# Convolution module, eight recurrent-gate heads and two gated FFNs with norms

A Trainium2 kernel in raw Bass, and a series of changes to it. Each change is traced through the code, then its result is given.

The kernel keeps the activations of 1024 prompt tokens and 8 streams of 16 in `X` and passes them through a convolution module, an FFN, eight recurrent heads (`F`, `Q`, `V`, `G`) and a second FFN. SP streams weight units into `WRAW`, gpsimd's `split` cuts each into `WH` and `WL`, and PE multiplies these with the high and low parts of the activations, `XH` and `XL`. Results land in PSUM: numbered tiles alternate between two sets of three banks, and the heads' smaller tiles have two `small` places, laid over the second set and over the norm banks `MB`. ACT takes squares, roots and activations, DVE applies `RSTD`, residual adds and gates, and gpsimd also sums squares into `ACC` for the FFN, head and final norms over `X`. Counting semaphores order the engines, among them `w_split`, `ps_full` and `ps_free`, `a_full` and `a_free`, `s_full` and `s_free`, `sq_rdy` and `sq_add`, `mb_full` and `mb_free`.

## The inputs

The reference program's inputs, by name, type and shape:

~~~text
x_prompt: float32 [1, 1024, 1024]
x_sample: float32 [8, 16, 1024]
cache_conv: float32 [1, 8, 30, 1024]
state_hgrn: float32 [1, 8, 8, 128, 128]
cache_ffn: float32 [2, 8, 2, 5632]
norm_mix_w: float32 [2, 1024]
norm_ffn_w: float32 [2, 1024]
norm_final_w: float32 [1024]
cv_w_pw1: float32 [1, 1024, 2048]
cv_b_pw1: float32 [1, 2048]
cv_w_dw: float32 [1, 31, 1024]
cv_b_dw: float32 [1, 1024]
cv_ln_g: float32 [1, 1024]
cv_ln_b: float32 [1, 1024]
cv_w_pw2: float32 [1, 1024, 1024]
cv_b_pw2: float32 [1, 1024]
hg_w_in: float32 [1, 1024, 4096]
hg_lb_logits: float32 [1, 1024]
hg_norm_w: float32 [1, 1024]
hg_w_o: float32 [1, 1024, 1024]
ff_w_up: float32 [2, 1024, 5632]
ff_b_up: float32 [2, 5632]
ff_w_dw: float32 [2, 3, 5632]
ff_b_dw: float32 [2, 5632]
ff_w_down: float32 [2, 2816, 1024]
ff_b_down: float32 [2, 1024]
~~~

## The kernel

This version passes the check below. Parts that the changes do not touch are left out, as marked.

~~~python
from contextlib import ExitStack
import concourse.bass as bass
from concourse import mybir
ALU = mybir.AluOpType
ACT = mybir.ActivationFunctionType
F32 = mybir.dt.float32
F32R = mybir.dt.float32r
U8 = mybir.dt.uint8
P = 128
D = 1024
SEQ = 1024
NB, NS = 8, 16
T = SEQ + NB * NS
KD = D // P
CONV_K = 31
PE_TAPS = 9
HIST = CONV_K - 1
FF = 2816
FT = FF // P
FGROUPS = FT // 2
HEADS = 8
EPS = 1e-6
NCH = 3
CW = T // NCH
LAST_PROMPT = SEQ - 2 * CW
TCH = T // P
PCH = SEQ // P
FFN_UNITS = 2 * FT + FT
FFN_TAIL = 6 * (FGROUPS - 2) + 5
FFN_STORED = [*range(FFN_TAIL), *(FFN_TAIL + x for x in (2, 3, 4, 0, 1, 5, 6))]
FFN_TILES = 2 * FT + FGROUPS * KD
HG_BIGS = 4 * HEADS
# ... lines 33 to 35 left out
U_HG = U_F0 + FFN_UNITS
U_WO = U_HG + HG_BIGS
U_F1 = U_WO + KD
UNITS = U_F1 + FFN_UNITS
T_PW1 = 0
T_LN = T_PW1 + 3 * KD
T_PW2 = T_LN + 2
T_F0 = T_PW2 + KD
T_HG = T_F0 + FFN_TILES
T_F1 = T_HG + KD
TILES = T_F1 + FFN_TILES
M_N0, M_F0, M_HG = 0, 3, 6
M_F1 = M_HG + 3
M_FIN = M_F1 + 3
P_N0, P_LN, P_F0, P_HG, P_WO, P_F1 = (KD * n for n in range(6))
Q_N0, Q_F0, Q_HG, Q_F1, Q_FIN = (KD * n for n in range(5))
(C_MIX0, C_MIX1, C_FFN0, C_FFN1, C_FIN, C_BA, C_BG, C_BDW, C_LNG, C_LNB, C_BPW2, C_BD0, C_BD1,
 C_LB, C_HGN) = range(15)
NPAR = 15
FW0, FW1, FW2, FBU, FBD = range(5)
LEVELS = 8
STREAM_LEVELS = 5
# ... lines 58 to 61 left out
BIGS = [("F", 0), ("Q", 0), ("V", 0)]
# ... lines 63 to 71 left out
SMALLS = []
# ... lines 73 to 75 left out
    SMALLS += [(_n, _h) for _n in ("KT", "DS", "NS", "O")]
SMALLS += [("SUM", HEADS - 1), ("RB", HEADS - 1)]
def big_no(what, h):
    return BIGS.index((what, h))
def small_no(what, h):
    return SMALLS.index((what, h))
NARROW = ("SUM", "L5", "L7", "NS")
def small_place(what):
    return 1 if what in NARROW else 0
def small_rank(what, h):
    return len([n for n, _ in SMALLS[:small_no(what, h)] if small_place(n) == small_place(what)])
def raw_count(u):
    twice = len([v for v in range(U_WO, min(u, U_F1 - 1) + 1) if v % 2 == u % 2])
    return 16 * (u // 2 + 1 + twice)
class Count:
    def __init__(self, sem):
        self.sem, self.n, self.i, self.per = sem, 0, 0, 0
    def inc(self, ins):
        self.n += 1
        return ins.then_inc(self.sem, 1)
# ... lines 96 to 99 left out
    def leave(self, times):
        assert self.n - self.start == self.per, (self.n - self.start, self.per)
        self.n = self.start + self.per * times
        self.i = self.per = 0
def build(nc, d_w, d_x, d_par, d_taps, d_ffp, d_fhist, d_chist, d_state, d_const, d_mask,
          o_y, o_convp, o_convs, o_hgp, o_hgs, o_ffn):
    with ExitStack() as ctx:
        def sb(name, shape, dt=F32):
            return ctx.enter_context(nc.sbuf_tensor(name, shape, dt))
        def sem(name):
            return ctx.enter_context(nc.semaphore(name))
        X = sb("X", [P, KD, T])
        XH = sb("XH", [P, KD, T], F32R)
        XL = sb("XL", [P, KD, T], F32R)
        WRAW = sb("WRAW", [P, 2, 1024])
        WH = sb("WH", [P, 2, 1024], F32R)
        WL = sb("WL", [P, 2, 1024], F32R)
        RSTD = sb("RSTD", [P, T])
        PAR = sb("PAR", [P, NPAR, KD])
        CONST = sb("CONST", [P, 2 * P + NB])
        IDENT = CONST[:, 0:P]
        ONES = CONST[:, P:2 * P]
        ROWM = CONST[:, 2 * P:2 * P + NB]
        SMALL = sb("SMALL", [P, 2 + 2 * KD + TCH])
        EPSC = SMALL[:, 0:1]
        LB = SMALL[:, 1:1 + KD]
        OMLB = SMALL[:, 1 + KD:1 + 2 * KD]
        R9 = SMALL[:, 1 + 2 * KD:1 + 2 * KD + TCH]
        PAD = SMALL[:, 1 + 2 * KD + TCH:]
        ARENA_F, FFN_F = 13056, 8448
        with nc.sbuf_tensor("HGA", [P, ARENA_F + 4 * T], F32) as HGA:
            pass
        with nc.sbuf_tensor("FFN_ARENA", [P, FFN_F], F32), \
                nc.sbuf_tensor("GH2", [P, 2, T], F32R) as GH2, nc.sbuf_tensor("GL2", [P, 2, T], F32R) as GL2:
            pass
        ARENA = sb("ARENA", [P, ARENA_F])
        GH = sb("GH", [P, 2, T], F32R)
        GL = sb("GL", [P, 2, T], F32R)
# ... lines 138 to 149 left out
        GW = HIST + SEQ + NB * (HIST + NS)
        GLU = cut(KD, GW)
        TAPS = cut(CONV_K, KD)
        DIAG = cut(PE_TAPS, P)
        at[0] = 0
        EXT = 2 + SEQ + NB * (2 + NS)
        CE = EXT - 2
        SQ = cut(2, T)
        ACC = cut(T)
        at[0] = 0
        U = cut(2, EXT)
        C = cut(2, EXT)
        GT = cut(T)
        FHIST = cut(2 * FT, 2 * NB)
        UOUT = cut(2 * FT, 2 + 2 * NB)
        FFP = cut(2 * FT, 5)
        NEGB = cut(2 * FT)
        CB = cut(2 * FT)
        assert at[0] <= FFN_F and FFN_F + 4 * T <= ARENA_F, at[0]
        at[0] = 0
        QFS = [cut(T, of=HGA) for _ in range(2)]
        KRS = [cut(T, of=HGA) for _ in range(2)]
        FG = cut(T, of=HGA)
        TOT = cut(T, of=HGA)
        GATE = cut(T, of=HGA)
        VF_FLAT = cut(T, of=HGA)
        VF = VF_FLAT.rearrange("p (c t) -> p c t", c=TCH)
        VT = cut(TCH, P, of=HGA)
        KT = cut(TCH, P, of=HGA)
        SC = cut(TCH, P, of=HGA)
        OSQ = cut(TCH, P, of=HGA)
        SIN = cut(NB, P, of=HGA)
        ST = cut(PCH, P, of=HGA)
        VM = cut(NB, P, of=HGA)
        MASK = cut(LEVELS * P // 4, of=HGA).bitcast(U8).rearrange("p (l c) -> p l c", l=LEVELS)
        XKEPT = nc.dram_tensor("x_kept", [KD, P, T], F32, kind="Internal").ap()
        BANKS = ctx.enter_context(nc.psum_tensor("BANKS", [P, 8, 512], F32))
        PS, MB = BANKS[:, 0:2 * NCH, :], BANKS[:, 2 * NCH:8, :]
        SMALL_AT = (NCH * 512, 2 * NCH * 512)
        FLAT = BANKS.rearrange("p b w -> p (b w)")
        def ps(n):
            return PS[:, (n % 2) * NCH:(n % 2 + 1) * NCH, 0:CW]
        def ps_bank(n, c):
            return PS[:, (n % 2) * NCH + c, 0:CW]
        def pieces(v):
            return v.rearrange("p (c w) -> p c w", c=NCH)
        def big_place(what, h):
            p = 1 if (what, h) == ("Q", 0) else 0
            return PS[:, p * NCH:(p + 1) * NCH, 0:CW]
        def small(what):
            p = small_place(what)
            return FLAT[:, SMALL_AT[p]:SMALL_AT[p] + (SEQ if p else T)]
        def chunk(what, c):
            return small(what)[:, c * P:(c + 1) * P]
        def ps_prompt(n):
            return (PS[:, (n % 2) * NCH:(n % 2) * NCH + 2, 0:CW], ps_bank(n, 2)[:, 0:LAST_PROMPT])
        def ps_streams(n):
            return ps_bank(n, 2)[:, LAST_PROMPT:CW].rearrange("p (b s) -> p b s", b=NB)
# ... lines 208 to 241 left out
        ca_done = sem("ca_done")
        silu_done = sem("silu_done")
        g_rdy = sem("g_rdy")
        g_hi = sem("g_hi")
        g_lo = sem("g_lo")
        a_full, a_free = sem("a_full"), sem("a_free")
        s_full, s_free = sem("s_full"), [sem("s_free0"), sem("s_free1")]
        kept, o_rdy = sem("kept"), sem("o_rdy")
        f_sig = sem("f_sig")
        gate_silu = sem("gate_silu")
        vm_rdy = sem("vm_rdy")
        kq = sem("kq")
        osq_rdy = sem("osq_rdy")
        dg_rdy = sem("dg_rdy")
        y_rdy = sem("y_rdy")
        def third(k):
            return slice(k * CW, (k + 1) * CW)
        def lin(i, per, c):
            return i * per + c if per else c
        def full(eng, n, i=0, per=0):
            eng.wait_ge(ps_full, lin(i, per, n + 1))
        def emptied(eng, n, i=0, per=0):
            eng.wait_ge(ps_free[n % 2], lin(i, per // 2, n // 2 + 1))
        def full_small(eng, what, h):
            eng.wait_ge(s_full, small_no(what, h) + 1)
        def emptied_small(eng, what, h):
            eng.wait_ge(s_free[small_place(what)], small_rank(what, h) + 1)
        def full_big(eng, what, h):
            eng.wait_ge(a_full, big_no(what, h) + 1)
        def emptied_big(eng, what, h):
            eng.wait_ge(a_free, big_no(what, h) + 1)
        def unit_tile(u):
            def ffn(x, t0):
                if x == 0:
                    return t0
                j, k = divmod(x - 1, 6)
                if x >= FFN_TAIL:
                    t, k = t0 + 1 + 12 * (FGROUPS - 2) + 4, x - FFN_TAIL
                    return t + (k if k < 3 else 3 + 3 + 4 * (k - 3))
                return t0 + 1 + 12 * j + (k if k < 4 else 4 + 3 + 4 * (k - 4))
# ... lines 282 to 293 left out
        def _(sp):
            def load(u, s):
                sp.dma_start(WRAW[:, s, :], d_w[u]).then_inc(raw_ld[s], 16)
            sp.dma_start(X[:, 0, :], d_x[0]).then_inc(x_in[0], 16)
            load(0, 0)
            for m in range(1, KD):
                sp.dma_start(X[:, m, :], d_x[m]).then_inc(x_in[m], 16)
            load(1, 1)
            def stretch(first, last):
                with sp.Fori(first // 2, last // 2) as i:
                    for s in range(2):
                        sp.wait_ge(w_split, i * 2 + (s - 1))
                        sp.dma_start(WRAW[:, s, :], d_w[bass.ds(i * 2 + s, 1), :, :].rearrange("a p c -> (a p) c")
                                     ).then_inc(raw_ld[s], 16)
            def ffn_end(u0):
                for x in range(FFN_TAIL - 1, FFN_UNITS):
                    sp.wait_ge(w_split, u0 + x - 1)
                    sp.dma_start(WRAW[:, (u0 + x) % 2, :], d_w[u0 + FFN_STORED[x]]).then_inc(raw_ld[(u0 + x) % 2], 16)
            stretch(2, U_F0 + FFN_TAIL - 1)
            ffn_end(U_F0)
            for a, big in enumerate(BIGS):
                u = U_HG + a
                sp.wait_ge(w_split, u - 1)
                sp.dma_start(WRAW[:, u % 2, :], d_w[STORED[big]]).then_inc(raw_ld[u % 2], 16)
            for m in range(KD):
                u, cols = U_WO + m, slice(m * P, (m + 1) * P)
                sp.wait_ge(w_split, u - 1)
                of_heads = WRAW[:, u % 2, :].rearrange("p (h c) -> p h c", h=HEADS)
                sp.dma_start(of_heads[:, 0:HEADS - 1, :],
                             d_w[W_OF_HEAD0:W_OF_HEAD0 + W_STEP * (HEADS - 2) + 1:W_STEP, :, cols]
                             .rearrange("h p c -> p h c")).then_inc(raw_ld[u % 2], 16)
                sp.dma_start(of_heads[:, HEADS - 1, :], d_w[U_F1 - 1, :, cols]).then_inc(raw_ld[u % 2], 16)
            stretch(U_F1, U_F1 + FFN_TAIL - 1)
            ffn_end(U_F1)
        @block.gpsimd
        def _(pool):
            def split(u, i=0, per=0, used=None):
                s = u % 2
                pool.wait_ge(raw_ld[s], lin(i, 8 * per, raw_count(u)))
                if U_HG <= u - 2 < U_WO:
                    pool.wait_ge(a_full, u - 2 - U_HG + 1)
                elif used is None and u >= 2:
                    used = (unit_tile(u - 2) + 1, 0)
                if used is not None:
                    pool.wait_ge(ps_full, lin(i, used[1], used[0]))
                one = WRAW[:, s, 0:1]
                nc.gpsimd.tensor_tensor(PAD, one, one, ALU.mult)
                nc.gpsimd.tensor_copy(WH[:, s, :], WRAW[:, s, :]).then_inc(w_hi, 1)
                pool.wait_ge(w_hi, lin(i, per, u + 1))
                nc.gpsimd.tensor_tensor(WL[:, s, :], WRAW[:, s, :], WH[:, s, :].bitcast(F32),
                                        ALU.subtract).then_inc(w_split, 1)
            def squares(q0):
                for m in range(KD):
                    square(q0, m)
            def square(q0, m):
                pool.wait_ge(sq_rdy, q0 + m + 1)
                if m == 0:
                    nc.gpsimd.tensor_copy(ACC, SQ[:, 0, :]).then_inc(sq_add, 1)
                else:
                    pool.wait_ge(sq_add, q0 + m)
                    nc.gpsimd.tensor_tensor(ACC, ACC, SQ[:, m % 2, :], ALU.add).then_inc(sq_add, 1)
            def loop(first, times, u, per_u, per_t):
                with pool.Fori(first, times) as i:
# ... lines 357 to 361 left out
            def ffn(u0):
                for u in range(u0 + 2, u0 + 7):
                    split(u)
                loop(1, FGROUPS - 1, u0 + 1, 6, 12)
                for u in range(u0 + 1 + 6 * (FGROUPS - 1), u0 + FFN_UNITS):
                    split(u)
# ... lines 368 to 377 left out
                split(U_PW2 + 2 + m)
                square(Q_F0, m)
            square(Q_F0, KD - 1)
            split(U_F0 + 1)
            ffn(U_F0)
            split(U_HG)
            squares(Q_HG)
            split(U_HG + 1)
            for u in range(U_HG + 2, U_F1):
                split(u)
            split(U_F1)
            squares(Q_F1)
            split(U_F1 + 1)
            ffn(U_F1)
            squares(Q_FIN)
        @block.tensor
        def _(pe):
            def free_slot(n, i=0, per=0):
                if per or n >= 2:
                    pe.wait_ge(ps_free[n % 2], lin(i, per // 2, n // 2))
            def product(n, parts, lows=None, hand_over=False, between=None):
                last = len(parts) - 1
                for k, (wh, wl, xh, xl) in enumerate(parts):
# ... lines 401 to 411 left out
                return ins
            def big(n, u, i=0, per_n=0, per_u=0, lows=None, hand_over=False, between=None):
                pe.wait_ge(w_split, lin(i, per_u, u + 1))
                free_slot(n, i, per_n)
                s = u % 2
                parts = [(WH[:, s, k * P:(k + 1) * P], WL[:, s, k * P:(k + 1) * P],
                          XH[:, k, :], XL[:, k, :]) for k in range(KD)]
                product(n, parts, lows, hand_over, between).then_inc(ps_full, 1)
            def stats(m0, q0):
                pe.wait_ge(sq_add, q0 + KD)
                for c in range(NCH):
                    if m0 + c >= 2:
                        pe.wait_ge(mb_free, m0 + c - 1)
                    nc.tensor.matmul(MB[:, (m0 + c) % 2, 0:CW], ONES, ACC[:, third(c)],
                                     start=True, stop=True).then_inc(mb_full, 1)
            def ffn(t0, u0, m0, q0, p0, g0):
                def down(n, u, j, per_n, per_u, gates, per_g, gh=GH, gl=GL):
                    pe.wait_ge(g_lo, lin(j, per_g, gates))
                    for m in range(KD):
                        v = u + m // 4
                        if m % 4 == 0:
                            pe.wait_ge(w_split, lin(j, per_u, v + 1))
                        free_slot(n + m, j, per_n)
                        a = (m % 4) * 2 * P
                        product(n + m, [(WH[:, v % 2, a + k * P:a + (k + 1) * P],
                                         WL[:, v % 2, a + k * P:a + (k + 1) * P],
                                         gh[:, k, :], gl[:, k, :]) for k in range(2)]).then_inc(ps_full, 1)
                big(t0, u0, lows=p0)
                stats(m0, q0)
                with pe.Fori(0, FGROUPS - 2) as j:
                    for k in range(4):
                        big(t0 + 1 + k, u0 + 1 + k, j, 12, 6)
                    down(t0 + 5, u0 + 5, j, 12, 6, g0 + 2, 2)
                n, u = t0 + 12 * (FGROUPS - 2), u0 + 6 * (FGROUPS - 2)
                for k in range(7):
                    big(n + 1 + k, u + 1 + k)
                down(n + 8, u + 8, 0, 0, 0, g0 + FT - 2, 0)
                down(n + 16, u + 10, 0, 0, 0, g0 + FT, 0, GH2, GL2)
# ... lines 450 to 496 left out
            def part(what, h, k0, k1, lows=None):
                a = big_no(what, h)
                s = (U_HG + a) % 2
                if k0 == 0:
                    pe.wait_ge(w_split, U_HG + a + 1)
                    if (what, h) == ("F", 0):
                        emptied(pe, T_HG - 2)
                    elif (what, h) == ("Q", 0):
                        emptied(pe, T_HG - 1)
                    elif (what, h) == ("V", 0):
                        emptied_big(pe, "F", 0)
                    else:
                        pe.wait_ge(a_free, a)
                for k in range(k0, k1):
                    if lows is not None:
                        pe.wait_ge(x_lo, lows + k + 1)
                    wh, wl = WH[:, s, k * P:(k + 1) * P], WL[:, s, k * P:(k + 1) * P]
                    for q, (w, x) in enumerate(((wh, XH), (wh, XL), (wl, XH))):
                        for c in range(NCH):
                            ins = nc.tensor.matmul(big_place(what, h)[:, c, :], w, x[:, k, third(c)],
                                                   start=(k == 0 and q == 0), stop=(k == KD - 1 and q == 2),
                                                   skip_group_check=True)
                if k1 == KD:
                    ins.then_inc(a_full, 1)
            def take(what, h):
                n = small_rank(what, h)
                if n:
                    pe.wait_ge(s_free[small_place(what)], n)
                elif small_place(what):
                    pe.wait_ge(mb_free, M_HG + 3)
                else:
                    emptied_big(pe, "Q", 0)
            def scores(l, h):
                if l == 0:
                    emptied_big(pe, "Q", h)
                pe.wait_ge(kq, h * (LEVELS + 1) + l + 1)
                what = f"L{l}"
                take(what, h)
                for c in range(TCH if l < STREAM_LEVELS else PCH):
                    a = slice(c * P, (c + 1) * P)
                    ins = nc.tensor.matmul(chunk(what, c), KRS[h % 2][:, a], QFS[h % 2][:, a], start=True, stop=True)
                ins.then_inc(s_full, 1)
            def values(h):
                emptied_big(pe, "V", h)
                take("VT", h)
                for c in range(TCH):
                    ins = nc.tensor.transpose(chunk("VT", c), VF[:, c, :], IDENT)
                ins.then_inc(s_full, 1)
            def keys(h):
                pe.wait_ge(kq, (h + 1) * (LEVELS + 1))
                take("KT", h)
                for c in range(TCH):
                    ins = nc.tensor.transpose(chunk("KT", c), KRS[h % 2][:, c * P:(c + 1) * P], IDENT)
                ins.then_inc(s_full, 1)
            def stream_states(h):
                emptied_small(pe, "KT", h)
                pe.wait_ge(vm_rdy, h + 1)
                take("NS", h)
                for b in range(0, NB, 4):
                    ins = nc.tensor.matmul(small("NS")[:, b * P:(b + 4) * P], KT[:, PCH, :], VM[:, b:b + 4, :],
                                           start=True, stop=True)
                ins.then_inc(s_full, 1)
            def state_steps(h):
                take("DS", h)
                for c in range(PCH):
                    ins = nc.tensor.matmul(chunk("DS", c), KT[:, c, :], VT[:, c, :], start=True, stop=True)
                ins.then_inc(s_full, 1)
            def outputs(h):
                emptied_small(pe, "DS", h)
                pe.wait_ge(state_in, 16 * (h + 1))
# ... lines 567 to 573 left out
                for b in range(NB):
                    a = PCH * P + b * NS
                    ins = nc.tensor.matmul(chunk("O", PCH)[:, b * NS:(b + 1) * NS], SIN[:, b, :],
                                           q[:, a:a + NS], start=False, stop=True, skip_group_check=True)
                ins.then_inc(s_full, 1)
            def sums(h):
                pe.wait_ge(osq_rdy, h + 1)
                take("SUM", h)
                for c in range(TCH):
                    ins = nc.tensor.matmul(small("SUM")[:, c:c + 1], OSQ[:, c, :], ONES[:, 0:1], start=True, stop=True)
                ins.then_inc(s_full, 1)
            def spread(h):
                pe.wait_ge(dg_rdy, h + 1)
                take("RB", h)
                for c in range(TCH):
                    ins = nc.tensor.matmul(chunk("RB", c), ONES, OSQ[:, c, :], start=True, stop=True)
                ins.then_inc(s_full, 1)
            part("F", 0, 0, KD, lows=P_HG)
            part("Q", 0, 0, 2)
            stats(M_HG, Q_HG)
            part("Q", 0, 2, KD)
            part("V", 0, 0, KD)
            scores(0, 0)
            part("G", 0, 0, 3)
            values(0)
            part("G", 0, 3, 6)
            scores(1, 0)
            part("G", 0, 6, KD)
# ... lines 602 to 668 left out
            part("G", h - 1, 6, 7)
            spread(h - 1)
            part("G", h - 1, 7, KD)
            scores(2, h)
            part("G", h, 0, 2)
            scores(3, h)
            part("G", h, 2, 4)
            scores(4, h)
            part("G", h, 4, 5)
            scores(5, h)
            part("G", h, 5, 6)
            scores(6, h)
            part("G", h, 6, 7)
            scores(7, h)
            part("G", h, 7, KD)
            keys(h)
            state_steps(h)
            stream_states(h)
            def projected(m, k0, k1):
                u = U_WO + m
                s = u % 2
                if k0 == 0:
                    pe.wait_ge(w_split, u + 1)
                    if m == 0:
                        emptied_big(pe, "G", HEADS - 1)
                    elif m == 1:
                        emptied_small(pe, "SUM", HEADS - 1)
                        emptied_small(pe, "RB", HEADS - 1)
                    else:
                        free_slot(T_HG + m)
                for k in range(k0, k1):
                    if m == 0:
                        pe.wait_ge(x_lo, P_WO + k + 1)
                    wh, wl = WH[:, s, k * P:(k + 1) * P], WL[:, s, k * P:(k + 1) * P]
                    for q, (w, x) in enumerate(((wh, XH), (wh, XL), (wl, XH))):
                        for c in range(NCH):
                            ins = nc.tensor.matmul(ps_bank(T_HG + m, c), w, x[:, k, third(c)],
                                                   start=(k == 0 and q == 0), stop=(k == KD - 1 and q == 2),
                                                   skip_group_check=True)
                    if m == KD - 1 and k < KD - 1:
                        ins.then_inc(x_used, 1)
                if k1 == KD:
                    ins.then_inc(ps_full, 1)
# ... lines 712 to 718 left out
            projected(1, 0, 2)
            projected(0, 7, KD)
            projected(1, 2, KD)
            for m in range(2, KD):
                projected(m, 0, KD)
            ffn(T_F1, U_F1, M_F1, Q_F1, P_F1, FT)
            stats(M_FIN, Q_FIN)
        @block.scalar
        def _(act):
            A = nc.scalar.activation
            ac = Count(av)
            def split_x(q0, p0, gain, source, late=None):
                def high(m):
                    A(XH[:, m, :], X[:, m, :], ACT.Identity, scale=PAR[:, gain, m:m + 1]).then_inc(x_hi, 1)
                for m in range(KD):
                    if late is not None and m == KD - 1:
                        for k in range(KD - 1):
                            act.wait_ge(x_used, late + k + 1)
                            high(k)
                    source(m)
                    if p0 is not None and late is None:
                        high(m)
                    if q0 + m >= 2:
                        act.wait_ge(sq_add, q0 + m - 1)
                    A(SQ[:, m % 2, :], X[:, m, :], ACT.Square).then_inc(sq_rdy, 1)
                if late is not None:
                    high(KD - 1)
            def rms(m0):
                for c in range(NCH):
                    act.wait_ge(mb_full, m0 + c + 1)
                    A(RSTD[:, third(c)], MB[:, (m0 + c) % 2, 0:CW], ACT.Sqrt, bias=EPSC, scale=1.0 / D
                      ).then_inc(mb_free, 1)
            act.dma_start(PAR[:], d_par).then_inc(const_in, 16)
            act.dma_start(CONST[:], d_const).then_inc(const_in, 16)
            act.dma_start(TAPS, d_taps).then_inc(hist_in, 16)
            act.wait_ge(const_in, 32)
            for m in range(KD):
                act.wait_ge(x_in[m], 16)
                A(XH[:, m, :], X[:, m, :], ACT.Identity, scale=PAR[:, C_MIX0, m:m + 1]).then_inc(x_hi, 1)
            for m in range(KD):
                if m >= 2:
# ... lines 760 to 820 left out
            def x_final(t):
                return lambda m: emptied(act, t - KD + m)
            def ffn(layer, t0, m0, q0, p0, gain, g0, late=None):
                x_final(t0)(0)
                act.dma_start(FHIST, d_fhist[layer]).then_inc(fpar_in, 16)
                act.dma_start(FFP, d_ffp[layer]).then_inc(fpar_in, 16)
                split_x(q0, p0, gain, x_final(t0), late)
                rms(m0)
                act.wait_ge(tab_rdy, layer + 1)
                def tap(n, slot, half, i, per_n, per_s, gates, per_g):
                    emptied(act, n, i, per_n)
                    act.wait_ge(g_rdy, lin(i, per_g, gates)) if per_g or gates else None
                    at = bass.ds(lin(i, per_s, slot), 1) if per_s else slice(slot, slot + 1)
                    A(C[:, half, 0:CE], U[:, half, 2:EXT], ACT.Identity, bias=CB[:, at],
                      scale=FFP[:, at, FW2:FW2 + 1].rearrange("p a b -> p (a b)")).then_inc(tap_done, 1)
                    bias = FFP[:, at, FBU:FBU + 1].rearrange("p a b -> p (a b)")
                    A(UOUT[:, at, 0:2].rearrange("p a b -> p (a b)"), U[:, half, SEQ:SEQ + 2], ACT.Identity, bias=bias)
                    ac.inc(A(UOUT[:, at, 2:].rearrange("p a (b s) -> p (a b) s", b=NB),
                             U[:, half, 2 + SEQ:].rearrange("p (b s) -> p b s", b=NB)[:, :, NS:NS + 2],
                             ACT.Identity, bias=bias))
                def silu(f, i, per):
                    act.wait_ge(ca_done, lin(i, per, f + 1))
                    A(C[:, 0, 0:CE], C[:, 0, 0:CE], ACT.Silu).then_inc(silu_done, 1)
                def high(f, i, per, done, per_t):
                    act.wait_ge(g_rdy, lin(i, per, f + 1))
                    act.wait_ge(ps_full, lin(i, per_t, done))
                    A(GH[:, (f - g0) % 2, :], GT, ACT.Copy).then_inc(g_hi, 1)
                def high_last(f):
                    act.wait_ge(g_rdy, f + 1)
                    A(GH2[:, (f - g0) % 2, :], GT, ACT.Copy).then_inc(g_hi, 1)
                f0 = layer * FT
                tap(t0, 0, 0, 0, 0, 0, g0, 0)
                silu(f0, 0, 0)
                def group(j, last):
                    if last:
                        n, s, g, f = t0 + 12 * (j - 1) + 4, 4 * j, g0 + 2 * j, f0 + 2 * j
                        j, pn, pslot, pf = 0, 0, 0, 0
                    else:
                        n, s, g, f, pn, pslot, pf = t0, 0, g0, f0, 12, 4, 2
                    tap(n + 1, s + 1, 1, j, pn, pslot, g, pf)
                    high_last(g) if last else high(g, j, pf, n + 1, pn)
                    tap(n + 2, s + 2, 0, j, pn, pslot, g + 1, pf)
                    silu(f + 1, j, pf)
                    tap(n + 3, s + 3, 1, j, pn, pslot, g + 1, pf)
                    high_last(g + 1) if last else high(g + 1, j, pf, n + 1, pn)
                    if not last:
                        tap(n + 4, s + 4, 0, j, pn, pslot, g + 2, pf)
                        silu(f + 2, j, pf)
                with act.Fori(0, FGROUPS - 1) as j:
                    ac.enter(j, 4)
                    group(j, False)
                    ac.leave(FGROUPS - 1)
                group(FGROUPS - 1, True)
                act.wait_ge(av, ac.now())
                act.dma_start(o_ffn[layer], UOUT).then_inc(ffn_out, 16)
            ffn(0, T_F0, M_F0, Q_F0, P_F0, C_FFN0, 0, late=0)
            def x_kept(m):
                x_final(T_HG)(m)
                act.dma_start(XKEPT[m], X[:, m, :]).then_inc(kept, 16)
            split_x(Q_HG, P_HG, C_MIX1, x_kept)
            rms(M_HG)
            act.wait_ge(ffn_out, 16)
            act.dma_start(VM, d_mask).then_inc(mask_in, 16)
            def load_state(h):
                act.dma_start(SIN, d_state[h]).then_inc(state_in, 16)
            def flat(v):
                return v.rearrange("p c t -> p (c t)")
            def sigmoid_f(h):
                emptied_big(act, "F", h)
                A(FG, FG, ACT.Sigmoid).then_inc(f_sig, 1)
            def tokens(what, h, dst):
                full_small(act, what, h)
                A(flat(dst), small(what), ACT.Copy).then_inc(s_free[small_place(what)], 1)
            def root(h):
                full_small(act, "SUM", h)
                A(R9, small("SUM")[:, 0:TCH], ACT.Sqrt, bias=EPSC, scale=1.0 / P
                  ).then_inc(s_free[small_place("SUM")], 1)
            def gate_of(h):
                emptied_big(act, "G", h)
                A(GATE, GATE, ACT.Silu).then_inc(gate_silu, 1)
            def states_out(h):
                emptied_small(act, "DS", h)
                act.dma_start(o_hgp[h], ST[:, PCH - 1, :]).then_inc(state_out, 16)
                emptied_small(act, "NS", h)
                act.dma_start(o_hgs[h], VM).then_inc(state_out, 16)
            def output_of(h):
                full_small(act, "O", h)
                A(flat(OSQ), small("O"), ACT.Square).then_inc(osq_rdy, 1)
                if h == 0:
                    act.wait_ge(kept, 16 * KD)
                A(X[:, h, :], small("O"), ACT.Copy).then_inc(s_free[small_place("O")], 1)
            def output_high(k):
                if k == HEADS - 2:
                    act.wait_ge(o_rdy, 1)
                else:
                    emptied_small(act, "RB", k)
                A(XH[:, k, :], X[:, k, :], ACT.Copy).then_inc(x_hi, 1)
            load_state(0)
            sigmoid_f(0)
# ... lines 920 to 941 left out
            output_high(HEADS - 1)
            for m in range(KD):
                act.wait_ge(x_lo, P_WO + m + 1)
                act.dma_start(X[:, m, :], XKEPT[m]).then_inc(x_in[m], 16)
            act.wait_ge(state_out, 32 * HEADS)
            ffn(1, T_F1, M_F1, Q_F1, P_F1, C_FFN1, FT, late=KD - 1)
            split_x(Q_FIN, None, None, x_final(TILES))
            rms(M_FIN)
            for m in range(KD):
                act.wait_ge(y_rdy, m + 1)
                act.dma_start(o_y[m], X[:, m, :]).then_inc(outs, 16)
            act.wait_ge(outs, 16 * KD)
            act.wait_ge(ffn_out, 32)
        @block.vector
        def _(dve):
            V = nc.vector
            dc = Count(dv)
            def mine():
                dve.wait_ge(dv, dc.now())
            V.memset(EPSC, EPS).then_inc(eps_rdy, 1)
            dve.wait_ge(const_in, 32)
            V.tensor_tensor(LB, PAR[:, C_LB, :], PAR[:, C_LB, :], ALU.subtract).then_inc(lb_in, 1)
            def low(p0, gain, m):
                dve.wait_ge(x_hi, p0 + m + 1)
                V.scalar_tensor_tensor(out=XL[:, m, :], in0=X[:, m, :], scalar=PAR[:, gain, m:m + 1],
                                       in1=XH[:, m, :].bitcast(F32), op0=ALU.mult, op1=ALU.subtract
                                       ).then_inc(x_lo, 1)
            def rstd(m0):
                for c in range(NCH):
                    dve.wait_ge(mb_free, m0 + c + 1)
                    dc.inc(V.reciprocal(RSTD[:, third(c)], RSTD[:, third(c)]))
                mine()
            def scaled(n, dst, free=True):
                ins = V.tensor_tensor(pieces(dst), ps(n), pieces(RSTD[:]), ALU.mult)
                return ins.then_inc(ps_free[n % 2], 1) if free else ins
            def scaled_apart(n, prompt, streams):
                two, rest = ps_prompt(n)
# ... lines 979 to 1067 left out
            def add(n, m, bias=None, i=0, per=0):
                full(dve, n, i, per)
                if bias is None:
                    ins = V.tensor_tensor(pieces(X[:, m, :]), ps(n), pieces(X[:, m, :]), ALU.add)
                else:
                    ins = V.scalar_tensor_tensor(out=pieces(X[:, m, :]), in0=ps(n), scalar=PAR[:, bias, m:m + 1],
                                                 in1=pieces(X[:, m, :]), op0=ALU.add, op1=ALU.add)
                ins.then_inc(ps_free[n % 2], 1)
# ... lines 1076 to 1084 left out
            def ffn(layer, t0, m0, g0, bias, hand_over):
# ... lines 1086 to 1143 left out
                def group(j, last):
                    if last:
                        j = FGROUPS - 2
                        n, s, g = t0 + 12 * j, 4 * j, g0 + 2 * j
                        j, pn, pslot, pg = 0, 0, 0, 0
                    else:
                        n, s, g, pn, pslot, pg = t0, 0, g0, 12, 4, 2
                    last_up[0], last_up[1] = (a0 + s + 1, pslot), None if not (s or pslot) else (a0 + s, pslot)
                    up(n + 1, s + 1, 1, j, pn, pslot, a0 + s + 1, pslot)
                    gate(g, j, pg)
                    up(n + 2, s + 2, 0, j, pn, pslot, a0 + s + 2, pslot)
                    last_up[0], last_up[1] = (a0 + s + 3, pslot), (a0 + s + 2, pslot)
                    up(n + 3, s + 3, 1, j, pn, pslot, a0 + s + 3, pslot)
                    gate(g + 1, j, pg)
                    if not last:
                        up(n + 4, s + 4, 0, j, pn, pslot, a0 + s + 4, pslot,
                           [lambda m=m: add(n + 5 + m, m, None, j, pn) for m in range(2)])
                        for m in range(2, KD):
                            add(n + 5 + m, m, None, j, pn)
                    else:
                        up(n + 4, s + 4, 0, 0, 0, 0, a0 + s + 4, 0)
                        last_up[0], last_up[1] = (a0 + s + 5, 0), (a0 + s + 4, 0)
                        up(n + 5, s + 5, 1, 0, 0, 0, a0 + s + 5, 0)
                        gate(g + 2, 0, 0, GH2, GL2)
                        up(n + 6, s + 6, 0, 0, 0, 0, a0 + s + 6, 0)
                        last_up[0], last_up[1] = (a0 + s + 7, 0), (a0 + s + 6, 0)
                        up(n + 7, s + 7, 1, 0, 0, 0, a0 + s + 7, 0, [None, lambda: add(n + 8, 0)])
                        gate(g + 3, 0, 0, GH2, GL2, lambda: add(n + 9, 1))
                        for m in range(2, KD):
                            add(n + 8 + m, m)
                with dve.Fori(0, FGROUPS - 2) as j:
                    dc.enter(j, 6)
                    group(j, False)
                    dc.leave(FGROUPS - 2)
                group(FGROUPS - 2, True)
                for m in range(KD):
                    add(t0 + FFN_TILES - KD + m, m, bias)
                    if hand_over and m:
                        low(*hand_over, m - 1)
                if hand_over:
                    low(*hand_over, KD - 1)
            ffn(0, T_F0, M_F0, 0, C_BD0, (P_HG, C_MIX1))
# ... lines 1186 to 1189 left out
            def blocks(l):
# ... lines 1191 to 1193 left out
                return TOT[:, a:a + w].rearrange("p (b h) -> p b h", h=2)
            def projected(what, h, dst):
                full_big(dve, what, h)
                if what == "G":
                    mine()
                V.tensor_tensor(pieces(dst), big_place(what, h), pieces(RSTD[:]), ALU.mult).then_inc(a_free, 1)
            def forget(h):
                dve.wait_ge(f_sig, h + 1)
                dc.inc(V.tensor_scalar(FG, FG, OMLB[:, h:h + 1], LB[:, h:h + 1], ALU.mult, ALU.add))
            def key(h):
                mine()
                V.tensor_scalar(KRS[h % 2], FG, -1.0, 1.0, ALU.mult, ALU.add).then_inc(kq, 1)
            def totals():
                for l in range(1, LEVELS):
                    if l > 1:
                        mine()
                    b = blocks(l - 1)[:, 0:tot[l][1], :]
                    a, w = tot[l]
                    dc.inc(V.tensor_tensor(TOT[:, a:a + w], b[:, :, 0], b[:, :, 1], ALU.mult))
# ... lines 1213 to 1264 left out
            def states(h):
                full_small(dve, "DS", h)
                a, w = tot[LEVELS - 1]
                for c in range(PCH):
# ... lines 1269 to 1275 left out
                    if c < PCH - 1:
                        dc.inc(ins)
                ins.then_inc(s_free[small_place("DS")], 1)
            def stream_states(h):
                full_small(dve, "NS", h)
# ... lines 1281 to 1285 left out
                vm = VM.rearrange("p b v -> p (b v)")
                V.tensor_tensor(vm, vm, small("NS"), ALU.add).then_inc(s_free[small_place("NS")], 1)
            def output_low(k):
                dve.wait_ge(x_hi, P_WO + k + 1)
                V.tensor_tensor(XL[:, k, :], X[:, k, :], XH[:, k, :].bitcast(F32), ALU.subtract
                                ).then_inc(x_lo, 1)
            rstd(M_HG)
            dve.wait_ge(ffn_out, 16)
            projected("F", 0, FG)
            projected("Q", 0, QFS[0])
            dve.wait_ge(mask_in, 16)
            dc.inc(V.memset(SC, 0.0))
            dc.inc(V.tensor_copy(MASK, VM))
            mine()
            forget(0)
            key(0)
            totals()
            projected("V", 0, VF_FLAT)
            for h in range(HEADS):
                if h:
# ... lines 1306 to 1359 left out
                low(P_F1, C_FFN1, m)
            dve.wait_ge(x_in[KD - 1], 48)
            add(T_HG + KD - 1, KD - 1)
            for m in range(KD - 2, KD):
                low(P_F1, C_FFN1, m)
            ffn(1, T_F1, M_F1, FT, C_BD1, None)
            rstd(M_FIN)
            for m in range(KD):
                V.scalar_tensor_tensor(out=X[:, m, :], in0=X[:, m, :], scalar=PAR[:, C_FIN, m:m + 1],
                                       in1=RSTD[:], op0=ALU.mult, op1=ALU.mult).then_inc(y_rdy, 1)
def kernel(x_prompt, x_sample, cache_conv, state_hgrn, cache_ffn,
           norm_mix_w, norm_ffn_w, norm_final_w,
           cv_w_pw1, cv_b_pw1, cv_w_dw, cv_b_dw, cv_ln_g, cv_ln_b, cv_w_pw2, cv_b_pw2,
           hg_w_in, hg_lb_logits, hg_norm_w, hg_w_o,
           ff_w_up, ff_b_up, ff_w_dw, ff_b_dw, ff_w_down, ff_b_down):
    import numpy as np
# ... lines 1376 to 1380 left out
    def units(w):
        return tiles(w).reshape(-1, P, 1024)
# ... lines 1383 to 1404 left out
    of = [dict(zip("QFVG", (w_in[k * HEADS + h] for k in range(4))),
               W=w_o[:, :, h, :].transpose(1, 0, 2).reshape(P, 1024)) for h in range(HEADS)]
# ... lines 1407 to 1437 left out
    for name, a in ins.items():
        a = np.ascontiguousarray(a)
        arrays["in_" + name] = a
        args.append(nc.dram_tensor("in_" + name, a.shape, mybir.dt.from_np(a.dtype), kind="ExternalInput").ap())
    outs = {"y": [KD, P, T], "convp": [P, KD, HIST], "convs": [KD, P, NB, HIST], "hgp": [HEADS, P, P],
            "hgs": [HEADS, P, NB, P], "ffn": [2, P, 2 * FT, 2 + 2 * NB]}
    for name, shape in outs.items():
        args.append(nc.dram_tensor("out_" + name, shape, F32, kind="ExternalOutput").ap())
# ... lines 1446 to 1457 left out
~~~

## The check

Each version is built for the chip and then run in the instruction-level simulator with its race detector on. The run must end, and the outputs must be finite and agree with the reference within bounds. A version can fail by a data race (a PSUM bank conflict among them), a semaphore race, a deadlock, NaN or inf, wrong values, a read of memory that it has not written, or a refusal by the build. The simulator fills memory that was never written with NaN and refuses most reads of bytes that still belong to an earlier tile.

## Change 1, to the kernel above

~~~diff
--- before.py
+++ after.py
@@ -245,6 +245,7 @@
         g_hi = sem("g_hi")
         g_lo = sem("g_lo")
         a_full, a_free = sem("a_full"), sem("a_free")
+        bank_read = sem("bank_read")
         s_full, s_free = sem("s_full"), [sem("s_free0"), sem("s_free1")]
         kept, o_rdy = sem("kept"), sem("o_rdy")
         f_sig = sem("f_sig")
@@ -381,12 +382,17 @@
             split(U_F0 + 1)
             ffn(U_F0)
             split(U_HG)
-            squares(Q_HG)
+            for m in range(KD - 3):
+                square(Q_HG, m)
             split(U_HG + 1)
-            for u in range(U_HG + 2, U_F1):
+            for m in range(KD - 3, KD):
+                square(Q_HG, m)
+            for u in range(U_HG + 2, U_WO + 2):
                 split(u)
-            split(U_F1)
-            squares(Q_F1)
+            for m in range(KD - 1):
+                split(U_WO + 2 + m)
+                square(Q_F1, m)
+            square(Q_F1, KD - 1)
             split(U_F1 + 1)
             ffn(U_F1)
             squares(Q_FIN)
@@ -503,8 +509,6 @@
                         emptied(pe, T_HG - 2)
                     elif (what, h) == ("Q", 0):
                         emptied(pe, T_HG - 1)
-                    elif (what, h) == ("V", 0):
-                        emptied_big(pe, "F", 0)
                     else:
                         pe.wait_ge(a_free, a)
                 for k in range(k0, k1):
@@ -518,6 +522,21 @@
                                                    skip_group_check=True)
                 if k1 == KD:
                     ins.then_inc(a_full, 1)
+            def first_values():
+                a = big_no("V", 0)
+                s = (U_HG + a) % 2
+                pe.wait_ge(w_split, U_HG + a + 1)
+                for c in range(NCH):
+                    if c < NCH - 1:
+                        pe.wait_ge(bank_read, c + 1)
+                    else:
+                        emptied_big(pe, "F", 0)
+                    for k in range(KD):
+                        wh, wl = WH[:, s, k * P:(k + 1) * P], WL[:, s, k * P:(k + 1) * P]
+                        for q, (w, x) in enumerate(((wh, XH), (wh, XL), (wl, XH))):
+                            ins = nc.tensor.matmul(big_place("V", 0)[:, c, :], w, x[:, k, third(c)],
+                                                   start=(k == 0 and q == 0), stop=(k == KD - 1 and q == 2))
+                ins.then_inc(a_full, 1)
             def take(what, h):
                 n = small_rank(what, h)
                 if n:
@@ -878,9 +897,9 @@
                 x_final(T_HG)(m)
                 act.dma_start(XKEPT[m], X[:, m, :]).then_inc(kept, 16)
             split_x(Q_HG, P_HG, C_MIX1, x_kept)
-            rms(M_HG)
             act.wait_ge(ffn_out, 16)
             act.dma_start(VM, d_mask).then_inc(mask_in, 16)
+            rms(M_HG)
             def load_state(h):
                 act.dma_start(SIN, d_state[h]).then_inc(state_in, 16)
             def flat(v):
@@ -1289,14 +1308,19 @@
                 dve.wait_ge(x_hi, P_WO + k + 1)
                 V.tensor_tensor(XL[:, k, :], X[:, k, :], XH[:, k, :].bitcast(F32), ALU.subtract
                                 ).then_inc(x_lo, 1)
-            rstd(M_HG)
             dve.wait_ge(ffn_out, 16)
-            projected("F", 0, FG)
+            dc.inc(V.memset(SC, 0.0))
+            dve.wait_ge(mask_in, 16)
+            dc.inc(V.tensor_copy(MASK, VM))
+            for c in range(NCH):
+                dve.wait_ge(mb_free, M_HG + c + 1)
+                dc.inc(V.reciprocal(RSTD[:, third(c)], RSTD[:, third(c)]))
+                mine()
+                if c == 0:
+                    full_big(dve, "F", 0)
+                V.tensor_tensor(FG[:, third(c)], big_place("F", 0)[:, c, :], RSTD[:, third(c)], ALU.mult
+                                ).then_inc(a_free if c == NCH - 1 else bank_read, 1)
             projected("Q", 0, QFS[0])
-            dve.wait_ge(mask_in, 16)
-            dc.inc(V.memset(SC, 0.0))
-            dc.inc(V.tensor_copy(MASK, VM))
-            mine()
             forget(0)
             key(0)
             totals()
~~~

The change interleaves gpsimd's `square` and `split` calls, moves the mask load and `SC` memset ahead of the HG norm, projects the first `F` bank by bank, and defines `first_values` without calling it. Two things are to be checked: whether `part("V", 0, ...)` starts only after its banks are read, and whether `SC`, `VM` and `MASK` are written only after the FFN's last use of that memory.

With its branch gone, `part("V", 0, 0, KD)` falls to `pe.wait_ge(a_free, a)`, and `BIGS` gives `("V", 0)` index 2. `V` takes banks 0 to 2, where `F` was; `Q` has banks 3 to 5. DVE raises `a_free` once at the third `F` multiply and once in `projected("Q", 0, QFS[0])`. The first two `F` multiplies raise `bank_read` and stand ahead of both on DVE's queue, strict FIFO by the Trainium skill's PSUM page. Count 2 therefore lies behind every read of `F`. It is reached, since the `Q` multiply needs `a_full` 2, given by `part("Q", 0, 2, KD)` before `V`.

`HGA`, which holds `SC`, `VM` and `MASK`, overlays `ARENA`, `GH` and `GL`. The last FFN users there are the `UOUT` store, counted by `ffn_out`, and PE's gate reads, finished when tile `T_HG - 1` is full. DVE's closing `add` waited for that tile, and `ffn_out` 16 precedes `memset(SC, 0.0)`. ACT passed `x_final(T_HG)(7)` and `ffn_out` 16 before loading `VM`. `MASK` is copied by DVE after `mask_in` 16. All three writes follow the FFN's last use.

Verdict: it passes the check.

Result: the version passed the check.

## Change 2, on top of change 1

~~~diff
--- before.py
+++ after.py
@@ -608,10 +608,10 @@
                     ins = nc.tensor.matmul(chunk("RB", c), ONES, OSQ[:, c, :], start=True, stop=True)
                 ins.then_inc(s_full, 1)
             part("F", 0, 0, KD, lows=P_HG)
-            part("Q", 0, 0, 2)
+            part("Q", 0, 0, 5)
             stats(M_HG, Q_HG)
-            part("Q", 0, 2, KD)
-            part("V", 0, 0, KD)
+            part("Q", 0, 5, KD)
+            first_values()
             scores(0, 0)
             part("G", 0, 0, 3)
             values(0)
~~~

The change issues five slices of the first `Q` instead of two before `stats(M_HG, Q_HG)` and replaces `part("V", 0, 0, KD)` with `first_values()`. Two things are to be checked: whether `bank_read` and `a_free` release each bank to `first_values` only after its `F` data is read, and whether the longer `Q` stretch before `stats` waits on nothing that itself depends on those statistics.

DVE's loop waits `full_big(dve, "F", 0)` at `c == 0`, and each multiply that reads `F` bank `c` itself carries the increment: `bank_read` for banks 0 and 1, `a_free` for bank 2. `first_values` writes `big_place("V", 0)[:, c, :]` after `bank_read` 1, `bank_read` 2 and `a_free` 1 in turn. Each bank gets its 24 matmuls, with one `start` and one `stop`, before the next bank begins. In `first_values` PE is thus only on a bank whose `F` data has been read, and any `F` read still left to DVE is of a later bank. One final increment brings `a_full` to 3, the count of `("V", 0)`.

`part("Q", 0, 0, 5)` waits for `w_split` at `U_HG + 2` and for `emptied(pe, T_HG - 1)`; `part("F", 0, 0, KD, lows=P_HG)` already awaited all eight low slices. gpsimd gives that split after squares 0 to 4. ACT's five inputs need FFN tile releases and `sq_add` up to 19, which squares 0 to 2 supply. `split(U_HG + 1)` adds a load and an FFN tile. None of these waits involves `mb_full`, `mb_free` or `RSTD`, so `stats(M_HG, Q_HG)` is reached, and squares 5 to 7 complete its `sq_add` 24.

Verdict: it passes the check.

Result: the version passed the check.

## Change 3, to the kernel above

~~~diff
--- before.py
+++ after.py
@@ -79,9 +79,9 @@
     return BIGS.index((what, h))
 def small_no(what, h):
     return SMALLS.index((what, h))
-NARROW = ("SUM", "L5", "L7", "NS")
+SECOND = ("L0", "RB", "L3", "L5", "L7", "DS", "O")
 def small_place(what):
-    return 1 if what in NARROW else 0
+    return 2 if what == "SUM" else 1 if what in SECOND else 0
 def small_rank(what, h):
     return len([n for n, _ in SMALLS[:small_no(what, h)] if small_place(n) == small_place(what)])
 def raw_count(u):
@@ -185,7 +185,7 @@
         XKEPT = nc.dram_tensor("x_kept", [KD, P, T], F32, kind="Internal").ap()
         BANKS = ctx.enter_context(nc.psum_tensor("BANKS", [P, 8, 512], F32))
         PS, MB = BANKS[:, 0:2 * NCH, :], BANKS[:, 2 * NCH:8, :]
-        SMALL_AT = (NCH * 512, 2 * NCH * 512)
+        SMALL_AT = (NCH * 512, NCH * 512 + T, NCH * 512 + 2 * T)
         FLAT = BANKS.rearrange("p b w -> p (b w)")
         def ps(n):
             return PS[:, (n % 2) * NCH:(n % 2 + 1) * NCH, 0:CW]
@@ -197,8 +197,8 @@
             p = 1 if (what, h) == ("Q", 0) else 0
             return PS[:, p * NCH:(p + 1) * NCH, 0:CW]
         def small(what):
-            p = small_place(what)
-            return FLAT[:, SMALL_AT[p]:SMALL_AT[p] + (SEQ if p else T)]
+            at = SMALL_AT[small_place(what)]
+            return FLAT[:, at:at + {"SUM": TCH, "NS": NB * P}.get(what, T)]
         def chunk(what, c):
             return small(what)[:, c * P:(c + 1) * P]
         def ps_prompt(n):
@@ -245,7 +245,7 @@
         g_hi = sem("g_hi")
         g_lo = sem("g_lo")
         a_full, a_free = sem("a_full"), sem("a_free")
-        s_full, s_free = sem("s_full"), [sem("s_free0"), sem("s_free1")]
+        s_full, s_free = sem("s_full"), [sem(f"s_free{p}") for p in range(3)]
         kept, o_rdy = sem("kept"), sem("o_rdy")
         f_sig = sem("f_sig")
         gate_silu = sem("gate_silu")
@@ -522,9 +522,8 @@
                 n = small_rank(what, h)
                 if n:
                     pe.wait_ge(s_free[small_place(what)], n)
-                elif small_place(what):
+                else:
                     pe.wait_ge(mb_free, M_HG + 3)
-                else:
                     emptied_big(pe, "Q", 0)
             def scores(l, h):
                 if l == 0:
@@ -557,6 +556,7 @@
                                            start=True, stop=True)
                 ins.then_inc(s_full, 1)
             def state_steps(h):
+                emptied_small(pe, "KT", h)
                 take("DS", h)
                 for c in range(PCH):
                     ins = nc.tensor.matmul(chunk("DS", c), KT[:, c, :], VT[:, c, :], start=True, stop=True)
@@ -672,16 +672,17 @@
             scores(2, h)
             part("G", h, 0, 2)
             scores(3, h)
-            part("G", h, 2, 4)
+            part("G", h, 2, 3)
             scores(4, h)
+            part("G", h, 3, 4)
+            scores(5, h)
             part("G", h, 4, 5)
-            scores(5, h)
+            scores(6, h)
             part("G", h, 5, 6)
-            scores(6, h)
+            scores(7, h)
             part("G", h, 6, 7)
-            scores(7, h)
+            keys(h)
             part("G", h, 7, KD)
-            keys(h)
             state_steps(h)
             stream_states(h)
             def projected(m, k0, k1):
@@ -693,6 +694,7 @@
                         emptied_big(pe, "G", HEADS - 1)
                     elif m == 1:
                         emptied_small(pe, "SUM", HEADS - 1)
+                        emptied_small(pe, "NS", HEADS - 1)
                         emptied_small(pe, "RB", HEADS - 1)
                     else:
                         free_slot(T_HG + m)
@@ -893,7 +895,7 @@
                 A(flat(dst), small(what), ACT.Copy).then_inc(s_free[small_place(what)], 1)
             def root(h):
                 full_small(act, "SUM", h)
-                A(R9, small("SUM")[:, 0:TCH], ACT.Sqrt, bias=EPSC, scale=1.0 / P
+                A(R9, small("SUM"), ACT.Sqrt, bias=EPSC, scale=1.0 / P
                   ).then_inc(s_free[small_place("SUM")], 1)
             def gate_of(h):
                 emptied_big(act, "G", h)
~~~

The change packs the small PSUM tiles into three adjoining places with their own `s_free` semaphores and issues `scores` and `keys` earlier among the `G` slices. Two things are to be checked: whether accesses to different `small` places sharing a PSUM bank are ordered as that bank requires, and whether `keys(h)` can get its `kq` and `take("KT", h)` counts before the last `G` slice is issued.

Place 0 covers `FLAT` columns 1536 to 2687 and place 1 columns 2688 to 3839. A bank is 512 columns, so bank 5, columns 2560 to 3071, holds the last 128 of place 0 and the first 384 of place 1. `scores(0, 0)` fills `L0` in place 1. The lines that read it are left out, but VectorE is the engine that prepares `SC` and `MASK` for the scores, and by the wait in `take` a read of a place 1 tile is reported on `s_free[1]`. `values(0)` then transposes into `VT` in place 0; its chunk 8 is columns 2560 to 2687.

Before that, PE waits `emptied_big(pe, "V", 0)`, which is `a_free` 3. `s_full` counts in issue order, so `L0` precedes `VT` in `SMALLS` and `VT` has rank 0 in its place: `take` waits `mb_free` 9 and `a_free` 2. DVE gives `a_free` 3 in `projected("V", 0, VF_FLAT)`, and no count here moves when `L0` is read. PE's write and VectorE's read of bank 5 are unordered. By the Trainium skill's PSUM page two engines collide on one bank and quadrant even at disjoint columns.

`keys(h)` needs `kq` at 9(h + 1), one above `scores(7, h)`, and `s_free[0]`. PE issues `values(0)` earlier, so bank 5 is met first.

Verdict: it fails with a data race.

Result: the version failed with a data race.

~~~text
PsumBankConflict: PSUM bank conflict (core 0): PE WRITE(BANKS) and the earlier DVE READ(BANKS) both use PSUM bank 5, partitions 0-31, and nothing orders them: the earlier instruction is DVE instruction #972 and engine PE is only synchronized with DVE instructions through #970. Two engines may not access one 2048-byte PSUM bank within the same 32-partition quadrant at the same time, reads included and whether or not their bytes overlap (here partitions 0-127 on DVE and 0-127 on PE): the bank is one single-ported RAM per partition and the hardware does not arbitrate. On trn2 the NEFF runs to completion and NRT reports TRAINIUM_NC_ERROR_TYPE_PSUM_COLLISION (NRT_EXEC_COMPLETED_WITH_ERR, code 1004), a colliding read can return corrupted data and a colliding Activation or DVE write is mostly dropped; measured for every pairing of a PE write, an Activation read or write and a DVE read or write in one block, clean across quadrants and across banks. Order the two with a semaphore wait, or put them on different banks. (neuron-cc's scheduler fences such pairs, in a pass concourse does not run; Tile serializes the accesses to each PSUM bank.)
[cut]
~~~

## Change 4, on top of change 2

~~~diff
--- before.py
+++ after.py
@@ -47,6 +47,7 @@
 M_N0, M_F0, M_HG = 0, 3, 6
 M_F1 = M_HG + 3
 M_FIN = M_F1 + 3
+Y_POOL = 2
 P_N0, P_LN, P_F0, P_HG, P_WO, P_F1 = (KD * n for n in range(6))
 Q_N0, Q_F0, Q_HG, Q_F1, Q_FIN = (KD * n for n in range(5))
 (C_MIX0, C_MIX1, C_FFN0, C_FFN1, C_FIN, C_BA, C_BG, C_BDW, C_LNG, C_LNB, C_BPW2, C_BD0, C_BD1,
@@ -255,6 +256,9 @@
         osq_rdy = sem("osq_rdy")
         dg_rdy = sem("dg_rdy")
         y_rdy = sem("y_rdy")
+        last_add, last_sq, fin_sums, fin_root = sem("last_add"), sem("last_sq"), sem("fin_sums"), sem("fin_root")
+        fin_diag, fin_spread, fin_copy = sem("fin_diag"), sem("fin_spread"), sem("fin_copy")
+        x_scaled, y_pool = sem("x_scaled"), sem("y_pool")
         def third(k):
             return slice(k * CW, (k + 1) * CW)
         def lin(i, per, c):
@@ -326,6 +330,9 @@
                 sp.dma_start(of_heads[:, HEADS - 1, :], d_w[U_F1 - 1, :, cols]).then_inc(raw_ld[u % 2], 16)
             stretch(U_F1, U_F1 + FFN_TAIL - 1)
             ffn_end(U_F1)
+            for m in range(Y_POOL):
+                sp.wait_ge(y_pool, m + 1)
+                sp.dma_start(o_y[m], X[:, m, :]).then_inc(outs, 16)
         @block.gpsimd
         def _(pool):
             def split(u, i=0, per=0, used=None):
@@ -395,7 +402,12 @@
             square(Q_F1, KD - 1)
             split(U_F1 + 1)
             ffn(U_F1)
-            squares(Q_FIN)
+            for m in range(KD - 2):
+                square(Q_FIN, m)
+            for m in range(Y_POOL):
+                pool.wait_ge(x_scaled, m + 1)
+                pool.wait_ge(fin_copy, NCH)
+                nc.gpsimd.tensor_tensor(X[:, m, :], X[:, m, :], RSTD[:], ALU.mult).then_inc(y_pool, 1)
         @block.tensor
         def _(pe):
             def free_slot(n, i=0, per=0):
@@ -741,7 +753,32 @@
             for m in range(2, KD):
                 projected(m, 0, KD)
             ffn(T_F1, U_F1, M_F1, Q_F1, P_F1, FT)
-            stats(M_FIN, Q_FIN)
+            def fin_sum(squares, c, start=False, stop=False):
+                for t in range(NCH):
+                    a = c * CW + t * P
+                    ins = nc.tensor.matmul(MB[:, 0, c * NCH + t:c * NCH + t + 1], squares[:, a:a + P], ONES[:, 0:1],
+                                           start=start and t == 0, stop=stop and t == NCH - 1, skip_group_check=True)
+                return ins
+            pe.wait_ge(mb_free, M_FIN)
+            pe.wait_ge(sq_add, Q_FIN + KD - 2)
+            for c in range(NCH):
+                fin_sum(ACC, c, start=c == 0)
+            pe.wait_ge(sq_rdy, Q_FIN + KD - 1)
+            for c in range(NCH):
+                fin_sum(SQ[:, 0, :], c)
+            for c in range(NCH):
+                pe.wait_ge(last_sq, c + 1)
+                ins = fin_sum(SQ[:, 1, :], c, stop=c == NCH - 1)
+            ins.then_inc(fin_sums, 1)
+            for p in range(2):
+                free_slot(TILES + p)
+                for c in range(NCH):
+                    pe.wait_ge(fin_diag, c + 1)
+                    for t in range(NCH):
+                        a = c * CW + t * P
+                        ins = nc.tensor.matmul(ps_bank(TILES + p, c)[:, t * P:(t + 1) * P], ONES, ACC[:, a:a + P],
+                                               start=True, stop=True)
+                ins.then_inc(fin_spread, 1)
         @block.scalar
         def _(act):
             A = nc.scalar.activation
@@ -1387,10 +1424,26 @@
             for m in range(KD - 2, KD):
                 low(P_F1, C_FFN1, m)
             ffn(1, T_F1, M_F1, FT, C_BD1, None)
-            rstd(M_FIN)
-            for m in range(KD):
-                V.scalar_tensor_tensor(out=X[:, m, :], in0=X[:, m, :], scalar=PAR[:, C_FIN, m:m + 1],
-                                       in1=RSTD[:], op0=ALU.mult, op1=ALU.mult).then_inc(y_rdy, 1)
+            full(dve, TILES - 1)
+            for c in range(NCH):
+                x = X[:, KD - 1, third(c)]
+                ins = V.scalar_tensor_tensor(out=x, in0=ps_bank(TILES - 1, c), scalar=PAR[:, C_BD1, KD - 1:KD], in1=x,
+                                             op0=ALU.add, op1=ALU.add)
+                ins.then_inc(last_add, 1)
+            dve.wait_ge(last_add, NCH)
+            dve.sem_inc(ps_free[(TILES - 1) % 2], 1)
+            dve.wait_ge(fin_root, 1)
+            dc.inc(V.reciprocal(R9, R9))
+            mine()
+            for c in range(NCH):
+                V.tensor_tensor(ACC[:, third(c)].rearrange("p (c t) -> p c t", c=NCH),
+                                IDENT.rearrange("p (a t) -> p a t", a=1).broadcast_to([P, NCH, P]),
+                                R9[:, c * NCH:(c + 1) * NCH].rearrange("p (c a) -> p c a", a=1)
+                                .broadcast_to([P, NCH, P]), ALU.mult).then_inc(fin_diag, 1)
+            dve.wait_ge(fin_spread, 1)
+            for m in range(Y_POOL, KD):
+                V.scalar_tensor_tensor(out=pieces(X[:, m, :]), in0=pieces(X[:, m, :]), scalar=PAR[:, C_FIN, m:m + 1],
+                                       in1=ps(TILES), op0=ALU.mult, op1=ALU.mult).then_inc(y_rdy, 1)
 def kernel(x_prompt, x_sample, cache_conv, state_hgrn, cache_ffn,
            norm_mix_w, norm_ffn_w, norm_final_w,
            cv_w_pw1, cv_b_pw1, cv_w_dw, cv_b_dw, cv_ln_g, cv_ln_b, cv_w_pw2, cv_b_pw2,
~~~

The change rewrites the final norm on the sync, gpsimd, tensor and vector engines, with PE summing squares through `fin_sum`, and leaves ACT's `split_x(Q_FIN, ...)`, `rms(M_FIN)` and output loop in place. Two things are to be checked: whether `last_sq`, `x_scaled`, `fin_root` and `fin_copy` receive the increments awaited, and whether the `mb_full` and `y_rdy` counts that ACT awaits are reached.

`last_sq`, `x_scaled`, `fin_root` and `fin_copy` are created here and awaited by PE, gpsimd, DVE and gpsimd; the added lines are all that name them, and none increments them. On ACT, `rms(M_FIN)` awaits `mb_full` 13, while PE's `fin_sum` raises only `fin_sums`. The output loop awaits `y_rdy` up to 8, and DVE gives 6. These waits would park the engines, but DVE reaches an earlier fault.

`ffn(1, T_F1, M_F1, FT, C_BD1, None)` still ends with `for m in range(KD)`, so its last `add` reads tile `TILES - 1` and writes all of `X[:, 7, :]`, raising `ps_free`. Next comes `full(dve, TILES - 1)`, a wait for `ps_full` 306 which that `add` had already passed. It says nothing about DVE's own write. The first new `scalar_tensor_tensor` then reads `X[:, KD - 1, third(0)]` as `in1` directly behind the writer.

The Trainium skill's VectorE page says the DRAIN does not make a same-engine read-after-write safe, and no semaphore separates the two. The read of `X` races the write, before DVE gets to `fin_root`. The same tile and bias are also added to `X[:, 7, :]` twice, so the sum is wrong in either order.

Verdict: it fails with a data race.

Result: the version failed with a data race.

~~~text
RaceCondition: Single-core race (core 0)
READ(X) without proper synchronization with prior op WRITE(X) which is DVE instruction #1863, but this READ is only synchronized with DVE instructions through #1861.
Prior Instruction I-14747 : DVE TensorScalarPtr wait:S[ps_full]>=306 out=[dt.float32@X_set+8064:[[9216, 128], [1, 1152]]] in=[dt.float32@BANKS_set+1536:[[4096, 128], [512, 3], [1, 384]], dt.float32@PAR_set+103:[[120, 128], [1, 1]], dt.float32@X_set+8064:[[9216, 128], [1, 1152]]] op0=AluOpType.add reverse0=False op1=AluOpType.add reverse1=False apply_transpose=False is_tensor_scalar_addr=False is_scalar_tensor_tensor=True is_tensor_tensor_scan=False negate_second_output=False  update:S[ps_free1]++1
[cut]
~~~
